# A change to a kernel

A Trainium2 kernel in Tile. Each change is traced through the code before it is run; then its result is given, and at the end why.

## The inputs

From the reference program:

~~~python
D_MODEL = 1024
BATCH = 1
SEQ = 512
DEPTH = 2
MEM_LEN = 256
MIX_WIDTH = D_MODEL
A_WIDTH = MIX_WIDTH // 2
HGRN_HEAD_DIM = 128
HGRN_HEADS = A_WIDTH // HGRN_HEAD_DIM
HGRN_CHUNK = 64
B_WIDTH = MIX_WIDTH - A_WIDTH
CONV_WIDTH = 31
C_WIDTH = MIX_WIDTH // 2
MOBA_HEAD_DIM = 64
MOBA_HEADS = C_WIDTH // MOBA_HEAD_DIM
MOBA_BLOCK = 256
MOBA_TOPK = 3
MOBA_QCHUNK = 64
D_WIDTH = MIX_WIDTH - C_WIDTH
SGU_CHUNK = 128
SGU_GROUPS = 4
SGU_GROUP_DIM = D_WIDTH // SGU_GROUPS
XA_HEADS = 4
XA_HEAD_DIM = D_MODEL // XA_HEADS
FFN_HIDDEN = ((-(-8 * D_MODEL // 3) + 255) // 256) * 256
EVEN_IN = 4 * A_WIDTH + 2 * B_WIDTH
ODD_IN = 3 * C_WIDTH + 2 * D_WIDTH
N_EVEN = (DEPTH + 1) // 2
N_ODD = DEPTH // 2
EPS = 1e-6
kernel_name = 'hybrid_hgrn2_conv_moba_sgu_trunk'
_first_inputs = setup_inputs
_narrow_inputs = setup_inputs
~~~

The reference program's inputs, by name, type and shape:

~~~text
x: float32 [1, 512, 1024]
mem: float32 [1, 256, 1024]
norm_mix: float32 [2, 1024]
norm_xattn: float32 [2, 1024]
norm_ffn: float32 [2, 1024]
mem_norm: float32 [1024]
final_norm: float32 [1024]
w_in_ab: float32 [1, 1024, 3072]
w_out_ab: float32 [1, 1024, 1024]
hgrn_lower_bounds: float32 [3, 512]
hgrn_out_norm: float32 [1, 512]
conv_dw_w: float32 [1, 31, 512]
conv_dw_b: float32 [1, 512]
conv_ln_g: float32 [1, 512]
conv_ln_b: float32 [1, 512]
w_in_cd: float32 [1, 1024, 2560]
w_out_cd: float32 [1, 1024, 1024]
sgu_ln_g: float32 [1, 512]
sgu_ln_b: float32 [1, 512]
sgu_w: float32 [1, 4, 128, 128]
sgu_b: float32 [1, 4, 128]
xa_wq: float32 [2, 1024, 1024]
xa_wkv: float32 [2, 1024, 2048]
xa_wo: float32 [2, 1024, 1024]
ffn_w_in: float32 [2, 1024, 5632]
ffn_w_out: float32 [2, 2816, 1024]
~~~

## The kernel

This version passes the check below. Parts that the changes do not touch are left out, as marked.

~~~python
from contextlib import ExitStack, nullcontext
import concourse.bass as bass
import concourse.tile as tile
from concourse import mybir
from concourse.masks import make_identity
from concourse._compat import with_exitstack
F32 = mybir.dt.float32
F32R = mybir.dt.float32r
I32 = mybir.dt.int32
AF = mybir.ActivationFunctionType
ALU = mybir.AluOpType
AX = mybir.AxisListType
P = 128
D = 1024
KT = D // P
T = 512
NT = T // P
MEM = 256
NM = MEM // P
FH = 2816
COLUMNS, _at = {}, 0
for _name, _n in (("norm_mix", 16), ("norm_xattn", 16), ("norm_ffn", 16), ("mem_norm", 8), ("final_norm", 8),
                  ("hgrn_out_norm", 4), ("conv_dw_b", 4), ("conv_ln_g", 4), ("conv_ln_b", 4), ("sgu_ln_g", 4),
                  ("sgu_ln_b", 4), ("conv_dw_w", 124)):
    COLUMNS[_name] = _at
    _at += _n
EPS = 1e-6
NEG = -3.0e38
SLOTS = 90
RAW_AHEAD = 8
SPLIT_AHEAD = 4
SPLIT_AHEAD_S = 6
SUM_AHEAD = 3
RAW_LIVE = 20
WARM = 2
POOL_CONV = 2
POOL_TAP = 1.8
DVE_TAP = 1.0
Z_LAG = 4
MOBA_S = 1.3
MOBA_T = 1.75
MOBA_LAG = 4
MOBA_AHEAD = 2
HGRN_LAG = 0
XA_Q = 1.5
XA_PV = 2.5
MOBA_O = 0.5
MOBA_PV = 3
SUM_LAG = 5.5
A_CONV = -100
A_Z = -50
A_HGRN = 100
A_MEM = -100
A_NORM = 100
class Inert:
    def __getattr__(self, name):
        return self
    def __call__(self, *args, **kwargs):
        return self
    def __getitem__(self, key):
        return self
class _Joined:
    def __init__(self, a, b):
        self.a, self.b = a, b
    def __len__(self):
        return len(self.a) + len(self.b)
    def __getitem__(self, k):
        if isinstance(k, slice):
            return (self.a + self.b)[k]
        return self.a[k] if k < len(self.a) else self.b[k - len(self.a)]
    def __iter__(self):
        return iter(self.a + self.b)
    def __contains__(self, x):
        return x in self.a or x in self.b
class Trunk:
    def __init__(self, ctx, tc, a, out, units=None):
        self.a, self.out = a, out
        self.dry = units is None
        self.units = [] if self.dry else units
        self.loads, self.raw, self.parts, self.kept = [], {}, [], {}
        self.split_at, self.load_at, self.sum_at, self.live = 0, 0, 0, 0
        self.n, self.streams, self.now, self.n_strassen = 0, [], 0.0, 0
        self.moba_done = 0
        if self.dry:
            self.nc = self.const = self.resid = self.big = self.small = Inert()
            self.psum = self.nc
            return
        self.tc, self.nc = tc, tc.nc
        pool = lambda name, bufs, **k: ctx.enter_context(tc.tile_pool(name=name, bufs=bufs, **k))
        self.const = pool("const", 1)
        self.resid = pool("resid", 1)
        self.big = pool("big", SLOTS)
        self.small = pool("small", 8)
        self.psum = pool("psum", 8, space=bass.MemoryType.PSUM)
    def uid(self, s):
        self.n += 1
        return f"{s}_{self.n}"
    def t(self, s, dt=F32):
        return self.big.tile([P, T], dt, tag="b", name=self.uid(s))
    def pair(self, s):
        return self.t(s + "h", F32R), self.t(s + "l", F32R)
    def ps(self, s):
        return self.psum.tile([P, 512], F32, tag="p", name=self.uid(s))
    def sm(self, s, n, dt=F32):
        return self.small.tile([P, n], dt, tag=f"s{n}", name=self.uid(s))
    def ahead(self, n):
        return nullcontext() if self.dry or not n else self.tc.high_priority(offset=n)
    def weave(self, stream, wait=0, ahead=0):
        self.streams.append([stream, self.now + wait, ahead])
    def tick(self, us):
        self.now += us
        for s in list(self.streams):
            if s[1] <= self.now:
                try:
                    with self.ahead(s[2]):
                        s[1] = self.now + (next(s[0]) or 0)
                except StopIteration:
                    self.streams.remove(s)
    def until(self, done):
        while not done():
            self.tick(0.5)
    def mm3(self, out, lhs, rhs, start, stop):
        seq = ((lhs[0], rhs[0]), (lhs[0], rhs[1]), (lhs[1], rhs[0]))
        for i, (w, x) in enumerate(seq):
            self.nc.tensor.matmul(out, lhsT=w, rhs=x, start=start and i == 0, stop=stop and i == 2,
                                  skip_group_check=True)
    def mm(self, out, lhs, rhs, start=True, stop=True):
        self.nc.tensor.matmul(out, lhsT=lhs, rhs=rhs, start=start, stop=stop, skip_group_check=True)
    def transpose(self, out, src):
        self.nc.tensor.transpose(out, src, self.ident)
    def his(self, *splits):
        for src, (hi, lo) in splits:
            self.nc.scalar.activation(hi, src, AF.Copy)
    def los(self, *splits):
        for src, (hi, lo) in splits:
            self.nc.vector.tensor_sub(lo, src, hi.bitcast(F32))
    def gain_his(self, *splits):
        for src, g, (hi, lo) in splits:
            self.nc.scalar.activation(hi, src, AF.Copy, scale=g)
    def gain_los(self, *splits):
        for src, g, (hi, lo) in splits:
            self.nc.vector.scalar_tensor_tensor(lo, src, g, hi.bitcast(F32), op0=ALU.mult, op1=ALU.subtract)
    def loads_of(self, i):
        item = self.units[i]
        if item[0] == "p":
            return [(i, item[1:])]
        _, unit, q, j, w, ca, cb, width = item
        names = {1: ("11",), 2: ("21",), 6: ("12", "22")}.get(q, ())
        return [((unit, n, j), (w, 2 * j + (n[0] == "2"), 1, cb if n[1] == "2" else ca, width)) for n in names]
    def load_units(self, ahead):
        while self.load_at < len(self.loads) and self.live < ahead:
            key, (w, k0, nk, c0, ncol) = self.loads[self.load_at]
            self.load_at += 1
            self.live += 1
            raw = self.t("wr")
            self.nc.sync.dma_start(raw[:, :nk * ncol].rearrange("p (k c) -> p k c", k=nk),
                                   w[k0 * P:(k0 + nk) * P, c0:c0 + ncol].rearrange("(k p) c -> p k c", p=P))
            self.raw[key] = raw
    def sums(self, i):
        item = self.units[i]
        if item[0] == "p":
            return
        _, unit, q, j, _, _, _, n = item
        nc, at = self.nc, lambda name: self.raw[unit, name, j][:, :n]
        if q in (6, 4):
            self.finish_of(self.raw[unit, "11" if q == 6 else "21", j])
        if q == 6:
            nc.vector.tensor_add(at("11"), at("11"), at("12"))
            self.raw[unit, "6", j] = self.t("w6")
            nc.vector.tensor_add(at("6"), at("11"), at("22"))
        if q == 7:
            nc.gpsimd.tensor_add(at("12"), at("12"), at("22"))
        if q == 4:
            nc.vector.tensor_add(at("21"), at("21"), at("6"))
    def sum_ahead(self, n):
        while self.sum_at < min(n, len(self.units)):
            self.load_for(self.sum_at)
            self.sums(self.sum_at)
            self.sum_at += 1
    def source(self, i):
        item = self.units[i]
        if item[0] == "p":
            self.live -= 1
            return self.raw.pop(i), item[3] * item[5]
        _, unit, q, j, _, _, _, n = item
        at = lambda name: self.raw[unit, name, j]
        if q == 6:
            return at("6"), n
        last = {5: "11", 7: "12", 4: "21", 3: "22"}.get(q)
        if last:
            self.live -= 1
            return self.raw.pop((unit, last, j)), n
        return at({1: "11", 2: "21"}[q]), n
    def first_loads(self, n):
        if not self.dry:
            if not self.loads:
                self.loads = [x for i in range(len(self.units)) for x in self.loads_of(i)]
            self.load_units(n)
    def load_for(self, i):
        while any(key not in self.raw for key, _ in self.loads_of(i)):
            self.load_units(self.live + 1)
    def split_next(self):
        item = self.units[self.split_at]
        self.load_for(self.split_at)
        self.sum_ahead(self.split_at + 1)
        raw, n = self.source(self.split_at)
        self.split_at += 1
        hi, lo = self.pair("w")
        self.his((raw[:, :n], (hi[:, :n], lo[:, :n])))
        self.parts.append([item, hi, lo, raw, n])
    def block(self, item):
        if self.dry:
            self.units.append(item)
            return self.nc, self.nc
        if not self.loads:
            self.loads = [x for i in range(len(self.units)) for x in self.loads_of(i)]
        s = item[0] == "s"
        self.load_units(RAW_LIVE if s else RAW_AHEAD)
        while not self.parts:
            self.split_next()
            self.finish_split()
        got, hi, lo, raw, n = self.parts.pop(0)
        if raw is not None:
            self.los((raw[:, :n], (hi[:, :n], lo[:, :n])))
        assert got[2 if s else 2:] == item[2:], (got, item)
        while self.split_at < len(self.units) and len(self.parts) < (SPLIT_AHEAD_S if s else SPLIT_AHEAD):
            self.split_next()
        if s and self.units[min(self.split_at + SUM_AHEAD, len(self.units) - 1)][0] == "s":
            self.sum_ahead(self.split_at + SUM_AHEAD)
        self.load_units(RAW_LIVE if s else RAW_AHEAD)
        return hi, lo
    def finish_of(self, raw):
        for part in self.parts:
            item, hi, lo, r, n = part
            if r is raw:
                self.los((r[:, :n], (hi[:, :n], lo[:, :n])))
                part[3] = None
    def unit(self, w, k0, nk, c0, ncol):
        hi, lo = self.block(("p", w, k0, nk, c0, ncol))
        shape = lambda x: x if self.dry else x[:, :nk * ncol].rearrange("p (k c) -> p k c", k=nk)
        return shape(hi), shape(lo)
    def finish_split(self):
        for part in self.parts:
            item, hi, lo, raw, n = part
            if raw is not None:
                self.los((raw[:, :n], (hi[:, :n], lo[:, :n])))
                part[3] = None
                return
    def proj_t(self, w, c0, acts, n=T, k0=0, order=None, accs=None, stop=True, size=2):
        begin = accs is None
        if begin:
            accs = [self.ps("pt") for _ in range(2)]
        groups = []
        for k in order or range(len(acts)):
            if groups and len(groups[-1]) < size and groups[-1][-1] == k - 1:
                groups[-1].append(k)
            else:
                groups.append([k])
        for gi, g in enumerate(groups):
            hi, lo = self.unit(w, k0 + g[0], len(g), c0, 256)
            for m in range(2):
                for i, k in enumerate(g):
                    s = slice(m * P, (m + 1) * P)
                    self.mm3(accs[m][:, :n], (hi[:, i, s], lo[:, i, s]), acts[k],
                             start=begin and gi == 0 and i == 0,
                             stop=stop and gi == len(groups) - 1 and i == len(g) - 1)
                    self.finish_split()
                    self.tick(3 * n / 2400)
        return accs
    def proj_tok(self, w, c0, acts, nt=NT):
        accs = [self.ps("pk") for _ in range(nt)]
        for k, (xh, xl) in enumerate(acts):
            hi, lo = self.unit(w, k, 1, c0, 512)
            for t in range(nt):
                s = slice(t * P, (t + 1) * P)
                self.mm3(accs[t], (xh[:, s], xl[:, s]), (hi[:, 0], lo[:, 0]), start=k == 0, stop=k == len(acts) - 1)
                self.finish_split()
                self.tick(0.65)
        return accs
# ... lines 280 to 296 left out
            for p in range(2):
                done(q, p, banks[home, p])
    def constants(self):
        nc, a, c = self.nc, self.a, self.const
        self.zeros = self.t("zeros")
        nc.vector.memset(self.zeros, 0.0)
        self.ident = c.tile([P, P], F32, name="ident")
        if not self.dry:
            make_identity(nc, self.ident)
        def ones(name, v, n):
            o = c.tile([P, n], F32, name=name)
            nc.vector.memset(o, v)
            return o
        self.o1024 = ones("o1024", 1.0 / 1024, 1)
        self.o512 = ones("o512", 1.0 / 512, P)
        self.o128 = ones("o128", 1.0 / 128, 1)
        self.mhalf = ones("mhalf", -0.5, 4)
        cols = a["columns"]
        self.cols = c.tile([P, cols.shape[1]], F32, name="cols")
        nc.scalar.dma_start(self.cols, cols)
        self.cw = self.cols[:, COLUMNS["conv_dw_w"]:]
    def vcol(self, name, k):
        i = COLUMNS[name] + k
        return self.cols[:, i:i + 1]
    def masks(self):
        g, c = self.nc.gpsimd, self.const
        self.tri = c.tile([P, 4, P], F32, name="tri")
        g.memset(self.tri, 1.0)
        g.affine_select(out=self.tri, in_=self.tri, compare_op=ALU.is_ge, fill=0.0, base=0,
                        pattern=[[0, 4], [1, P]], channel_multiplier=-1)
        g.memset(self.tri[0:64, :, 64:128], 0.0)
        self.rev = c.tile([P, P], F32, name="rev")
        g.memset(self.rev, 1.0)
        g.affine_select(out=self.rev, in_=self.rev, compare_op=ALU.is_ge, fill=0.0, base=-1,
                        pattern=[[-1, P]], channel_multiplier=1)
        g.memset(self.rev[64:128, 0:64], 0.0)
        self.causal = c.tile([P, T], F32, name="causal")
        g.memset(self.causal, 0.0)
        g.affine_select(out=self.causal, in_=self.causal, compare_op=ALU.is_ge, fill=NEG, base=T - P,
                        pattern=[[-1, T]], channel_multiplier=1)
    def lower_bound(self):
        nc = self.nc
        hb = [self.t("hb") for _ in range(3)]
        for i in range(3):
            nc.sync.dma_start(hb[i], self.a["hgrn_lower_bounds"][0 + i].partition_broadcast(P))
        m = self.t("hm")
        yield 12
        nc.vector.tensor_max(m, hb[0], hb[1])
        nc.vector.tensor_max(m, m, hb[2])
        for i in range(3):
            nc.vector.tensor_sub(hb[i], hb[i], m)
        yield 3
        for i in range(3):
            nc.scalar.activation(hb[i], hb[i], AF.Exp)
        yield 3
        nc.vector.tensor_add(m, hb[0], hb[1])
        nc.vector.tensor_add(m, m, hb[2])
        yield 1
        for i in range(4):
            s = slice(i * P, (i + 1) * P)
            nc.vector.reciprocal(m[:, s], m[:, s])
            yield 1
        nc.vector.tensor_mul(hb[0], hb[0], m)
        nc.vector.tensor_scalar(hb[1], hb[0], -1.0, 1.0, op0=ALU.mult, op1=ALU.add)
        self.lb, self.oml = hb[0], hb[1]
    def tok_rstd(self, ms, n, s):
        e, r = self.sm(s + "e", 4), self.sm(s + "r", 4)
        self.nc.vector.tensor_scalar(e[:, :n], ms, EPS, None, op0=ALU.add)
        self.nc.gpsimd.tensor_tensor(r[:, :n], e[:, :n], self.mhalf[:, :n], op=ALU.pow)
        return r
    def spread(self, r, n=NT):
        ps = self.ps("spread")
        for t in range(n):
            self.transpose(ps[:, t * P:(t + 1) * P], r[:, t:t + 1].to_broadcast([P, P]))
        return ps
    def colsum_tok(self, srcs, ones, n=NT):
        ps = self.ps("cst")
        for i, src in enumerate(srcs):
            for t in range(n):
                self.mm(ps[:, t:t + 1], src[:, t * P:(t + 1) * P], ones[:, :1], start=i == 0 and t == 0,
                        stop=i == len(srcs) - 1)
        return ps
    def square(self, k):
        nc = self.nc
        if self.ssum is None:
            self.ssum = self.t("ssum")
            nc.scalar.activation(self.ssum, self.x[k], AF.Square)
        else:
            sq = self.t("sq")
            nc.scalar.activation(sq, self.x[k], AF.Square)
            nc.gpsimd.tensor_add(self.ssum, self.ssum, sq)
    def new_x(self):
        self.xg, self.ssum = [None] * KT, None
        self.xc = [None] * 4
    def x_norm(self, every=True):
        self.r = self.rb = None
        yield SUM_LAG
        r = self.tok_rstd(self.colsum_tok([self.ssum], self.o1024)[:, :NT], NT, "xn")
        if every:
            yield 2
            ps = self.spread(r)
            rb = self.t("rb")
            self.nc.vector.tensor_copy(rb, ps)
            self.rb = rb
        self.r = r
    def load_x(self):
        nc = self.nc
        self.xpair = [self.resid.tile([P, 2, T], F32, name=f"x{k}", tag=f"x{k}") for k in range(KT // 2)]
# ... lines 405 to 415 left out
        for k in range(0, KT, 2):
            parts = []
            for i in (k, k + 1):
                self.xg[i] = self.pair("xg")
                parts.append((self.x[i], self.vcol("norm_mix", i), self.xg[i]))
            self.gain_his(*parts)
            self.gain_los(*parts)
        def squares():
            for k in range(KT):
                self.square(k)
                yield 1.2
            self.weave(self.x_norm(), 2.5, A_NORM)
# ... lines 428 to 430 left out
    def out_proj(self, w, acts, g, order=None, k0=0, partial=False, late=None):
# ... lines 432 to 435 left out
        def done(mp, accs):
# ... lines 437 to 445 left out
            elif g is not None:
                parts = []
                for k in pairs:
                    self.xg[k] = self.pair("xg")
                    parts.append((self.x[k], self.vcol(g[0], g[1] * KT + k), self.xg[k]))
                self.gain_his(*parts)
# ... lines 452 to 470 left out
    def combine(self, mp, g):
        nc = self.nc
        a, b = slice(0, T // 2), slice(T // 2, T)
        g0, g1, c = self.t("g0"), self.t("g1"), self.t("c56")
        for i, f in enumerate((g0, g1)):
            k = 2 * mp + i
            nc.scalar.activation(f, self.x[k], AF.Copy, scale=self.vcol(g[0], g[1] * KT + k))
        if mp % 2 == 0:
            self.c3 = self.t("c3"), self.pair("a3")
        c3, p3 = self.c3
        h = b if mp % 2 else a
        nc.vector.tensor_sub(c[:, a], g0[:, b], g1[:, b])
        nc.vector.tensor_sub(g0[:, b], g0[:, a], g0[:, b])
        nc.gpsimd.tensor_sub(c[:, b], c[:, a], g0[:, a])
        nc.gpsimd.tensor_add(c3[:, h], g1[:, a], c[:, b])
        pairs = [self.pair("xc") for _ in range(3)]
        splits = list(zip((g0, g1, c), pairs)) + [(c3[:, h], tuple(x[:, h] for x in p3))]
        self.his(*splits)
        self.los(*splits)
        part = lambda pr, s: tuple(x[:, s] for x in pr)
        self.xc[mp] = {1: part(pairs[0], a), 7: part(pairs[0], b), 2: part(pairs[1], a), 4: part(pairs[1], b),
                       5: part(pairs[2], a), 6: part(pairs[2], b), 3: part(p3, h)}
    def mem_prep(self):
        nc = self.nc
        self.mem = None
        mt = [self.t("mem") for _ in range(KT // 2)]
        halves = [slice(i * MEM, (i + 1) * MEM) for i in range(2)]
        for kp in range(KT // 2):
            nc.scalar.dma_start(mt[kp].rearrange("p (k m) -> p k m", k=2),
                                self.a["mem"][2 * kp * P:(2 * kp + 2) * P, :].rearrange("(k p) m -> p k m", p=P))
        yield 6
        sqs = [self.t("msq") for _ in range(KT // 2)]
        for kp in range(KT // 2):
            nc.scalar.activation(sqs[kp], mt[kp], AF.Square)
            if kp:
                nc.gpsimd.tensor_add(sqs[0], sqs[0], sqs[kp])
            yield 1
        acts = []
        for kp in range(KT // 2):
            hi, lo = self.pair("mg")
            parts = [(mt[kp][:, s], self.vcol("mem_norm", 2 * kp + i), (hi[:, s], lo[:, s]))
                     for i, s in enumerate(halves)]
            self.gain_his(*parts)
            yield 1
            self.gain_los(*parts)
            acts += [p[2] for p in parts]
            yield 1
        r = self.tok_rstd(self.colsum_tok([sqs[0][:, s] for s in halves], self.o1024, NM)[:, :NM], NM, "mr")
        yield 4
        rm = self.const.tile([P, NM], F32, name="rm")
        nc.vector.tensor_copy(rm, r[:, :NM])
        rmb = self.const.tile([P, MEM], F32, name="rmb")
        nc.vector.tensor_copy(rmb, self.spread(rm, NM)[:, :MEM])
        self.mem, self.mem_r = acts, (rm, rmb)
    def mem_again(self):
        nc = self.nc
        self.mem = None
        halves = [slice(i * MEM, (i + 1) * MEM) for i in range(2)]
        acts = []
        for kp in range(KT // 2):
            mt = self.t("mem")
            nc.scalar.dma_start(mt.rearrange("p (k m) -> p k m", k=2),
                                self.a["mem"][2 * kp * P:(2 * kp + 2) * P, :].rearrange("(k p) m -> p k m", p=P))
            yield 4
            hi, lo = self.pair("mg")
            parts = [(mt[:, s], self.vcol("mem_norm", 2 * kp + i), (hi[:, s], lo[:, s]))
                     for i, s in enumerate(halves)]
            self.gain_his(*parts)
            yield 1
            self.gain_los(*parts)
            acts += [p[2] for p in parts]
            yield 1
        self.mem = acts
    def mem_kv(self, l):
        nc = self.nc
        w = self.a["xa_wkv"][l]
        self.until(lambda: self.mem is not None)
        acts, (rm, rmb) = self.mem, self.mem_r
        kT = []
        for hp in range(KT // 2):
            accs = self.proj_t(w, hp * 256, acts, n=MEM)
            hi, lo = self.pair("kT")
            f = self.t("kf")
            ss = [slice(i * MEM, (i + 1) * MEM) for i in range(2)]
            for i in range(2):
                nc.vector.tensor_mul(f[:, ss[i]], accs[i][:, :MEM], rmb)
            self.his((f, (hi, lo)))
            self.los((f, (hi, lo)))
            kT += [(hi[:, s], lo[:, s]) for s in ss]
        v = [[None] * 2 for _ in range(NM)]
        for half in range(2):
            accs = self.proj_tok(w, D + half * 512, acts, nt=NM)
            parts = []
            for t in range(NM):
                v[t][half] = self.pair("vx")
                parts.append((accs[t], rm[:, t:t + 1], v[t][half]))
            self.gain_his(*parts)
            self.gain_los(*parts)
        self.kv = kT, v
    def cross_head(self, h, q, rs, nrs, o):
        nc = self.nc
        kT, v = self.kv
        halves = [slice(i * MEM, (i + 1) * MEM) for i in range(2)]
        ps = []
        def norm(p, su):
            ri = self.sm("ri", 2)
            nc.vector.reciprocal(ri, su)
            for i, s in enumerate(halves):
                nc.gpsimd.tensor_scalar(p[:, s], p[:, s], ri[:, i:i + 1], 1.0, op0=ALU.mult, op1=ALU.mult)
            ps.append(p)
        for tp in range(NT // 2):
            sc = self.ps("sc")
            for i in range(2):
                ts = slice((2 * tp + i) * P, (2 * tp + i + 1) * P)
                for k in range(2):
                    self.mm3(sc[:, halves[i]], (q[k][0][:, ts], q[k][1][:, ts]), kT[2 * h + k],
                             start=k == 0, stop=k == 1)
            mx, nb, su = (self.sm(s, 2) for s in ("mx", "nb", "su"))
            nc.vector.reduce_max(mx, sc.rearrange("p (a b) -> p a b", a=2), axis=AX.X)
            nc.vector.tensor_mul(nb, mx, nrs[:, 2 * tp:2 * tp + 2])
            p = self.t("p")
            for i, s in enumerate(halves):
                nc.scalar.activation(p[:, s], sc[:, s], AF.Exp, bias=nb[:, i:i + 1],
                                     scale=rs[:, 2 * tp + i:2 * tp + i + 1], accum_out=su[:, i:i + 1])
            yield 1.3
            norm(p, su)
        yield 1.5
        pt = [self.ps("pt") for _ in range(NM)]
        for tp in range(NT // 2):
            for i in range(2):
                for m in range(NM):
                    t = 2 * tp + i
                    self.transpose(pt[m][:, t * P:(t + 1) * P], ps[tp][:, i * MEM + m * P:i * MEM + (m + 1) * P])
            if tp == 0:
                yield 0.5
        pT = [self.pair("pT") for _ in range(NM)]
        splits = [(pt[m], pT[m]) for m in range(NM)]
        self.his(*splits)
# ... lines 609 to 612 left out
        for e in range(2):
            c = h * 256 + e * P
            half, cs = c // 512, slice(c % 512, c % 512 + P)
            for m in range(NM):
                self.mm3(ac[e], (v[m][half][0][:, cs], v[m][half][1][:, cs]), pT[m], start=m == 0, stop=m == NM - 1)
            if e == 0:
                yield 0
        out = [self.pair("o") for _ in range(2)]
        splits = [(ac[e], out[e]) for e in range(2)]
        self.his(*splits)
# ... lines 623 to 625 left out
    def cross(self, l):
# ... lines 627 to 630 left out
        for h in range(4):
            accs = self.proj_t(wq, h * 256, self.xg)
            q = [self.pair("q") for _ in range(2)]
            splits = [(accs[i], q[i]) for i in range(2)]
            self.his(*splits)
# ... lines 636 to 643 left out
    def ffn_unit(self, w, c, width, h):
        nc = self.nc
        xc, n = self.xc, width
        late, held = [], {}
        def done(q, p, bank):
            late.append((q, p, bank))
            if q != 1:
                self.until(lambda: self.r is not None)
            if self.r is not None:
                flush()
        def flush():
            for q, p, bank in late:
                evict(q, p, bank[:, :n])
            late.clear()
        def evict(q, p, bank):
# ... lines 659 to 672 left out
            elif q == 4:
                s = self.t("fs")[:, :n]
                nc.vector.scalar_tensor_tensor(s, bank, r2, held[7, p], op0=ALU.mult, op1=ALU.add)
                nc.scalar.activation(s, s, AF.Silu)
                nc.gpsimd.tensor_mul(h[p + 2], h[p + 2], s)
            else:
                h[p] = self.t("fh")[:, :n]
                nc.vector.scalar_tensor_tensor(h[p], bank, r1, held[6, p], op0=ALU.mult, op1=ALU.subtract)
                nc.gpsimd.tensor_mul(h[p], h[p], held[2, p])
        self.strassen(w, c, FH + c, width, xc, done)
    def hidden(self, h, nk, out):
        for k in range(nk):
            ps = self.ps("ht")
            for t in range(NT):
                self.transpose(ps[:, t * P:(t + 1) * P], h[t][:, k * P:(k + 1) * P])
            pr = self.pair("h")
            self.his((ps, pr))
            yield 1
            self.los((ps, pr))
            out[k] = pr
            yield 1.5
# ... lines 694 to 710 left out
    def conv(self, i, c, out):
# ... lines 712 to 716 left out
        for s in range(1, 31):
            if i < POOL_CONV:
                m = self.t("cm")
                nc.scalar.activation(m[:, s:], c[:, :T - s], AF.Copy, scale=wk(30 - s))
                nc.gpsimd.tensor_add(o[:, s:], o[:, s:], m[:, s:])
            else:
                nc.vector.scalar_tensor_tensor(o[:, s:], c[:, :T - s], wk(30 - s), o[:, s:],
# ... lines 724 to 728 left out
    def convs(self, c, out, which):
        for i in which:
            while c[i] is None:
                yield 0
            yield from self.conv(i, c[i], out)
    def conv_norm(self, cv, o):
# ... lines 735 to 749 left out
        for i in range(4):
            sqs.append(self.t("csq"))
            nc.scalar.activation(sqs[i], cv[i], AF.Square)
            if i:
                nc.gpsimd.tensor_add(sqs[0], sqs[0], sqs[i])
        yield 6
        r = self.tok_rstd(self.colsum_tok(sqs[:1], self.o512)[:, :NT], NT, "cn")
# ... lines 757 to 760 left out
        for i in range(4):
            nc.vector.tensor_mul(cv[i], cv[i], rb)
            splits.append((cv[i], self.pair("ob")))
        yield 1
        for i in range(4):
# ... lines 766 to 769 left out
        for i in range(4):
            self.los(splits[i])
            o[4 + i] = splits[i][1]
            yield 0
    def hgrn_head(self, h, q, sg, lnf, kf, kd, v, out):
        nc = self.nc
        hs = slice(h * P, (h + 1) * P)
        am = self.t("am")
        nc.gpsimd.memset(am, 0.0)
        cum = self.ps("cum")
        for t in range(NT):
# ... lines 781 to 789 left out
        at = [banks[n % 2][:, (n // 2) * P:(n // 2 + 1) * P] for n in range(7)]
        for n in range(7):
            half = slice(64 * (n % 2), 64 * (n % 2) + 64)
            self.mm(at[n], kd[n // 2][half, hs], v[n // 2][half, hs])
        nc.vector.tensor_mul(en, kfT, en)
        nc.vector.tensor_mul(q, q, ep)
# ... lines 796 to 828 left out
        nc.vector.tensor_mul(o, o, ps)
        pr = self.pair("oa")
        self.his((o, pr))
        yield 1
        self.los((o, pr))
        out[h] = pr
    def mixer0(self):
# ... lines 836 to 841 left out
        for cp in range(2):
            bb = self.proj_t(w, 2560 + cp * 256, xg, size=2)
            if cp == 0:
                aa = self.proj_t(w, 2048, xg)
                self.until(lambda: self.rb is not None)
                self.weave(self.mem_prep(), 0, A_MEM)
            s = [self.t("gb") for _ in range(2)]
            for i in range(2):
                nc.vector.tensor_mul(s[i], bb[i], self.rb)
                nc.scalar.activation(s[i], s[i], AF.Sigmoid)
            if cp:
                aa = self.proj_t(w, 2048 + cp * 256, xg)
            for i in range(2):
                c = self.t("c")
                nc.vector.tensor_mul(c, aa[i], self.rb)
                nc.vector.tensor_mul(c, c, s[i])
                cv[2 * cp + i] = c
        ff = self.proj_tok(w, 512, xg)
        kf = [self.t("f") for _ in range(NT)]
        for t in range(NT):
            nc.scalar.activation(kf[t], ff[t], AF.Sigmoid, scale=self.r[:, t:t + 1])
        lnf, kd, v = [], [], []
        def gates():
            for t in range(NT):
                nc.vector.tensor_mul(kf[t], kf[t], self.oml)
                nc.vector.tensor_add(kf[t], kf[t], self.lb)
                yield 1
            for t in range(NT):
                lnf.append(self.t("lnf"))
                nc.scalar.activation(lnf[t], kf[t], AF.Ln)
            yield 2.6
            for t in range(NT):
                nc.vector.tensor_scalar(kf[t], kf[t], -1.0, 1.0, op0=ALU.mult, op1=ALU.add)
            for t in range(NT):
                ps = self.ps("rev")
                self.mm(ps, self.rev, lnf[t])
                k = self.t("kd")
                nc.scalar.activation(k, ps, AF.Exp)
                yield 1.3
                nc.vector.tensor_mul(k, k, kf[t])
                kd.append(k)
        self.until(lambda: self.lb is not None)
        self.weave(gates(), 1)
        ii = self.proj_tok(w, 1024, xg)
        for t in range(NT):
            vt = self.t("v")
            nc.scalar.activation(vt, ii[t], AF.Copy, scale=self.r[:, t:t + 1])
            v.append(vt)
        o = [None] * KT
        for hp in range(2):
            gg = self.proj_t(w, 1536 + hp * 256, xg)
            sg, q = [], []
            for i in range(2):
                g = self.t("sg")
                nc.vector.tensor_mul(g, gg[i], self.rb)
                nc.scalar.activation(g, g, AF.Silu)
                sg.append(g)
            qq = self.proj_t(w, hp * 256, xg)
            for i in range(2):
                g = self.t("hq")
                nc.vector.tensor_mul(g, qq[i], self.rb)
                nc.scalar.activation(g, g, AF.Silu)
                q.append(g)
            self.until(lambda: len(kd) == NT)
            for i in range(2):
                self.weave(self.hgrn_head(2 * hp + i, q[i], sg[i], lnf, kf, kd, v, o), HGRN_LAG * i, A_HGRN)
        self.weave(self.conv_norm(cvo, o))
        self.mem_kv(0)
        self.until(lambda: None not in o[:4])
        self.out_proj(self.a["w_out_ab"][0], o, ("norm_xattn", 0), late=4)
    def moba_scores(self, q, k, rs, nrs, p):
        nc = self.nc
        def norm(pt, n, su):
            ri = self.sm("mri", 1)
            nc.vector.reciprocal(ri, su)
            nc.gpsimd.tensor_scalar(pt[:, :n], pt[:, :n], ri, 1.0, op0=ALU.mult, op1=ALU.mult)
        for h in range(8):
            while q[h // 2] is None or h - self.moba_done > MOBA_AHEAD:
# ... lines 920 to 924 left out
            for t in range(NT):
# ... lines 926 to 931 left out
                mx, nb, su = (self.sm(s, 1) for s in ("mmx", "mnb", "msu"))
                nc.vector.tensor_tensor_reduce(out=ps[:, :n], in0=ps[:, :n], in1=self.causal[:, T - n:], op0=ALU.add,
                                               op1=ALU.max, scale=1.0, scalar=NEG, accum_out=mx)
                nc.vector.tensor_mul(nb, mx, nrs[:, t:t + 1])
                pt = self.t("mp")
# ... lines 937 to 941 left out
    def moba(self, p, v, o):
# ... lines 943 to 945 left out
        for h in range(8):
# ... lines 947 to 956 left out
            for b, js in enumerate(((0,), (1, 3), (2,))):
# ... lines 958 to 964 left out
                self.los(*splits)
                hi, lo = self.pair("mpT")
                splits = [(ps[:, :n], (hi[:, :n], lo[:, :n]))]
                self.his(*splits)
# ... lines 969 to 982 left out
            if e == 0:
                f = self.t("mo")
            g, sides = self.t("mg"), (slice(0, 64), slice(64, 128))
            nc.scalar.copy(g[sides[e]], ac[sides[1 - e]])
            yield MOBA_O
            nc.vector.tensor_add(f[sides[e]], ac[sides[e]], g[sides[e]])
            if e:
                pr = self.pair("oc")
                self.his((f, pr))
                yield 1
                self.los((f, pr))
                o[h // 2] = pr
    def stack_v(self, v, half):
        vz = self.t("vz", F32R)
        both = vz.rearrange("p (h i d) -> p h i d", h=4, i=2)
        fs = v[:, half * 256:(half + 1) * 256].rearrange("p (h d) -> p h d", h=4)
        self.nc.scalar.activation(both[:, :, 0], fs, AF.Copy)
        self.nc.vector.tensor_sub(both[:, :, 1], fs, both[:, :, 0].bitcast(F32))
        return vz
    def sgu_constants(self):
        nc, a = self.nc, self.a
        self.sgu = None
        sbb, ws, ones = self.t("sbb"), self.t("ws"), self.t("ones")
        nc.gpsimd.dma_start(sbb, a["sgu_b"][0].rearrange("g t -> (g t)").partition_broadcast(P))
        g4 = ws.rearrange("p (g s) -> p g s", g=4)
        nc.gpsimd.dma_start(g4, a["sgu_w"])
        nc.gpsimd.memset(ones, 1.0)
        nc.gpsimd.affine_select(out=g4, in_=g4, compare_op=ALU.is_ge, fill=0.0, base=0,
                                pattern=[[0, 4], [1, P]], channel_multiplier=-1)
        yield 10
        ps = self.ps("sws")
        self.mm(ps, ones[:, :P], ws)
        yield 1
        for g in range(4):
            s = slice(g * P, (g + 1) * P)
            nc.vector.scalar_tensor_tensor(sbb[:, s], ps[:, s], self.vcol("sgu_ln_b", g), sbb[:, s],
                                           op0=ALU.mult, op1=ALU.add)
        self.sgu = ws, sbb
    def mixer1(self):
        nc, a = self.nc, self.a
        w = a["w_in_cd"][0]
        xg = self.xg
        self.weave(self.sgu_constants())
        self.weave(self.mem_again(), 20)
        q, k = [None] * 4, [None] * 4
        o = [None] * KT
        sides = slice(0, 64), slice(64, 128)
        def keys(pp):
            kk = self.proj_t(w, 512 + pp * 256, xg)
            self.until(lambda: self.rb is not None)
            for i in range(2):
                f = self.t("mk")
                nc.vector.tensor_mul(f, kk[i], self.rb)
                both, lo = [self.t("mkh", F32R) for _ in range(2)], self.t("mkl", F32R)
                for e, s in enumerate(sides):
                    self.his((f[s], (both[e][s], None)))
                    self.los((f[s], (both[e][s], lo[s])))
                for e, s in enumerate(sides):
                    self.his((f[s], (both[e][sides[1 - e]], None)))
                k[2 * pp + i] = both, lo
        def queries(pp):
            qq = self.proj_t(w, pp * 256, xg)
            for i in range(2):
                both = [self.t("mq", F32R) for _ in range(2)]
                splits = [(qq[i][s], (both[e][s], both[e][sides[1 - e]])) for e, s in enumerate(sides)]
                self.his(*splits)
                self.los(*splits)
                q[2 * pp + i] = both
        self.weave(self.x_norm(), 0, A_NORM)
        keys(0)
        rs, nrs = self.sm("mrs", 4), self.sm("mnrs", 4)
        nc.vector.tensor_scalar(rs, self.r, 0.125, None, op0=ALU.mult)
        nc.vector.tensor_scalar(nrs, self.r, -0.125, None, op0=ALU.mult)
        vv = self.proj_tok(w, 1024, xg)
        v = []
        for t in range(NT):
            f = self.t("mv")
            nc.scalar.activation(f, vv[t], AF.Copy, scale=self.r[:, t:t + 1])
            v.append(f)
# ... lines 1062 to 1082 left out
        def znorm():
            for t in range(NT):
# ... lines 1085 to 1090 left out
                nc.vector.tensor_scalar(e, mv.rearrange("p (g b) -> p g b", b=2)[:, :, 1], EPS, None, op0=ALU.add)
                nc.gpsimd.tensor_tensor(rz, e, self.mhalf, op=ALU.pow)
                yield 1.5
                for g in range(4):
# ... lines 1095 to 1099 left out
        def gates():
            for g in range(4):
                while not ready:
                    yield 0.5
                ws, sbb = self.sgu
                ps = self.ps("mix")
                for t in range(NT):
                    self.mm(ps[:, t * P:(t + 1) * P], zn[t][:, g * P:(g + 1) * P], ws[:, g * P:(g + 1) * P])
                yield 1
                m = self.t("m")
                nc.vector.scalar_tensor_tensor(
                    m.rearrange("p (a b) -> p a b", a=4), ps.rearrange("p (a b) -> p a b", a=4),
                    self.vcol("sgu_ln_g", g), sbb[:, None, g * P:(g + 1) * P].to_broadcast([P, 4, P]),
                    op0=ALU.mult, op1=ALU.add)
                nc.gpsimd.tensor_mul(m, m, us[g])
                pr = self.pair("od")
                self.his((m, pr))
                yield 1
# ... lines 1118 to 1124 left out
    def finish(self):
        nc = self.nc
        w, mp, acts, k0 = self.tail
        units = []
        def half(ts):
            accs = []
            for m in range(2):
                s = slice(m * P, (m + 1) * P)
                accs.append(self.ps("pt"))
                for u, k in enumerate(range(0, len(acts), 2)):
                    if u == len(units):
                        units.append(self.unit(w, k0 + k, min(2, len(acts) - k), mp * 256, 256))
                    hi, lo = units[u]
                    for i, (xh, xl) in enumerate(acts[k:k + 2]):
# ... lines 1139 to 1143 left out
        def norm(ts, accs):
# ... lines 1145 to 1156 left out
            for kp in (3, 0, 1, 2):
                for k in (2 * kp, 2 * kp + 1):
# ... lines 1159 to 1162 left out
                    elif kp < 2 and k % 2:
                        nc.gpsimd.tensor_mul(x, x, rb[:, :256])
                    else:
                        nc.vector.tensor_mul(x, x, ps[:, :256])
                nc.sync.dma_start(self.out[2 * kp * P:(2 * kp + 2) * P, ts].rearrange("(k p) t -> p k t", p=P),
                                  self.xpair[kp][:, :, ts])
        for h in range(2):
            ts = slice(h * 256, (h + 1) * 256)
            self.weave(norm(ts, half(ts)))
        self.until(lambda: not self.streams)
    def run(self):
        self.lb = None
        self.load_x()
        self.mixer0()
        self.cross(0)
        self.ffn(0)
        self.mixer1()
        self.cross(1)
        self.ffn(1)
        self.finish()
@with_exitstack
def trunk_kernel(ctx: ExitStack, tc: tile.TileContext, a, out):
    plan = Trunk(ctx, tc, a, out)
    plan.run()
    real = Trunk(ctx, tc, a, out, plan.units)
    with tc.manual_schedule(engines={tc.nc.tensor.engine}):
        real.run()
_INS = ['hgrn_lower_bounds', 'w_in_ab', 'w_out_ab', 'w_in_cd', 'w_out_cd', 'sgu_b',
        'xa_wq', 'xa_wkv', 'xa_wo', 'ffn_w_in', 'ffn_w_out']
def lay_out(inputs):
    import numpy as np
    arrays = {name: np.ascontiguousarray(inputs[name]) for name in _INS}
    arrays["x"] = np.ascontiguousarray(np.asarray(inputs["x"])[0].T)
    arrays["mem"] = np.ascontiguousarray(np.asarray(inputs["mem"])[0].T)
    arrays["columns"] = np.ascontiguousarray(
        np.concatenate([np.asarray(inputs[name]).reshape(-1, P) for name in COLUMNS]).T)
    arrays["sgu_w"] = np.ascontiguousarray(np.asarray(inputs["sgu_w"])[0].transpose(2, 0, 1))
    return arrays
def lay_back(out):
    import numpy as np
    return np.ascontiguousarray(out.T)[None]
def kernel(**inputs):
    import concourse.bacc as _bacc
    import concourse.tile as _tile
    from concourse import mybir as _mybir
    from concourse.bass_utils import run_bass_kernel_spmd as _run
    nc = _bacc.Bacc("TRN2", target_bir_lowering=False, num_devices=1)
    arrays, args = {}, {}
    for name, a in lay_out(inputs).items():
        arrays[f"in_{name}_dram"] = a
        args[name] = nc.dram_tensor(f"in_{name}_dram", a.shape, _mybir.dt.from_np(a.dtype), kind="ExternalInput").ap()
    out = nc.dram_tensor("out_0_dram", (D, T), _mybir.dt.float32, kind="ExternalOutput").ap()
# ... lines 1215 to 1219 left out
~~~

## The check

Each version is built for the chip and then run in the instruction-level simulator with its race detector on. The run must end, and the outputs must be finite and agree with the reference within bounds. A version can fail by a data race, a semaphore race, a deadlock, NaN or inf, wrong values, a read of memory that it has not written, or a refusal by the build. The simulator fills memory that was never written with NaN and refuses most reads of bytes that still belong to an earlier tile. Tile gives a tile its slot at its first write; tiles of one tag take their slots in the order in which the code first writes them, while other ready work may be reordered; a deadlock over slots is found when the kernel is built. The race detector takes semaphore waits and drains, with what follows from them, as order. Queue order serves between TensorE's matmuls and transposes, except in the row-tile case below; on another engine it does not order a compute instruction's write after an earlier compute instruction's read, whatever the distance. It also counts as data races, when nothing orders them, two engines on one PSUM bank and 32-partition quadrant, reads included; two matmuls from different row tiles of one tiling mode into one bank and quadrant; and two Pool instructions in which different Q7 cores both read or both write the same 16 partitions, the cores being counted from each operand's start partition. A wait on an engine's compute instruction covers its earlier compute instructions. Most reads of SBUF or PSUM bytes last written under another tensor's name are refused, padding included.

## Change 1, to the kernel above

~~~diff
--- before.py
+++ after.py
@@ -26,7 +26,9 @@
     _at += _n
 EPS = 1e-6
 NEG = -3.0e38
-SLOTS = 90
+SLOTS = 52
+RAW_SLOTS = 24
+SPLIT_SLOTS = 14
 RAW_AHEAD = 8
 SPLIT_AHEAD = 4
 SPLIT_AHEAD_S = 6
@@ -82,7 +84,7 @@
         self.n, self.streams, self.now, self.n_strassen = 0, [], 0.0, 0
         self.moba_done = 0
         if self.dry:
-            self.nc = self.const = self.resid = self.big = self.small = Inert()
+            self.nc = self.const = self.resid = self.big = self.wraw = self.wsplit = self.small = Inert()
             self.psum = self.nc
             return
         self.tc, self.nc = tc, tc.nc
@@ -90,6 +92,8 @@
         self.const = pool("const", 1)
         self.resid = pool("resid", 1)
         self.big = pool("big", SLOTS)
+        self.wraw = pool("wraw", RAW_SLOTS)
+        self.wsplit = pool("wsplit", SPLIT_SLOTS)
         self.small = pool("small", 8)
         self.psum = pool("psum", 8, space=bass.MemoryType.PSUM)
     def uid(self, s):
@@ -99,6 +103,8 @@
         return self.big.tile([P, T], dt, tag="b", name=self.uid(s))
     def pair(self, s):
         return self.t(s + "h", F32R), self.t(s + "l", F32R)
+    def w(self, s, dt=F32):
+        return self.wraw.tile([P, T], dt, tag="wr", name=self.uid(s))
     def ps(self, s):
         return self.psum.tile([P, 512], F32, tag="p", name=self.uid(s))
     def sm(self, s, n, dt=F32):
@@ -152,7 +158,7 @@
             key, (w, k0, nk, c0, ncol) = self.loads[self.load_at]
             self.load_at += 1
             self.live += 1
-            raw = self.t("wr")
+            raw = self.w("wr")
             self.nc.sync.dma_start(raw[:, :nk * ncol].rearrange("p (k c) -> p k c", k=nk),
                                    w[k0 * P:(k0 + nk) * P, c0:c0 + ncol].rearrange("(k p) c -> p k c", p=P))
             self.raw[key] = raw
@@ -166,7 +172,7 @@
             self.finish_of(self.raw[unit, "11" if q == 6 else "21", j])
         if q == 6:
             nc.vector.tensor_add(at("11"), at("11"), at("12"))
-            self.raw[unit, "6", j] = self.t("w6")
+            self.raw[unit, "6", j] = self.w("w6")
             nc.vector.tensor_add(at("6"), at("11"), at("22"))
         if q == 7:
             nc.gpsimd.tensor_add(at("12"), at("12"), at("22"))
@@ -205,7 +211,7 @@
         self.sum_ahead(self.split_at + 1)
         raw, n = self.source(self.split_at)
         self.split_at += 1
-        hi, lo = self.pair("w")
+        hi, lo = [self.wsplit.tile([P, T], F32R, tag="ws", name=self.uid("w" + x)) for x in "hl"]
         self.his((raw[:, :n], (hi[:, :n], lo[:, :n])))
         self.parts.append([item, hi, lo, raw, n])
     def block(self, item):
@@ -549,7 +555,7 @@
         kT = []
         for hp in range(KT // 2):
             accs = self.proj_t(w, hp * 256, acts, n=MEM)
-            hi, lo = self.pair("kT")
+            hi, lo = [self.w("kT" + x, F32R) for x in "hl"]
             f = self.t("kf")
             ss = [slice(i * MEM, (i + 1) * MEM) for i in range(2)]
             for i in range(2):
@@ -562,7 +568,7 @@
             accs = self.proj_tok(w, D + half * 512, acts, nt=NM)
             parts = []
             for t in range(NM):
-                v[t][half] = self.pair("vx")
+                v[t][half] = [self.w("vx" + x, F32R) for x in "hl"]
                 parts.append((accs[t], rm[:, t:t + 1], v[t][half]))
             self.gain_his(*parts)
             self.gain_los(*parts)
~~~

### Trace

1. The hunks in order:
   - Constants: `SLOTS` goes from 90 to 52, and `RAW_SLOTS = 24` and `SPLIT_SLOTS = 14` are new.
   - Dry branch: `wraw` and `wsplit` become `Inert`.
   - Pools: two new SBUF pools are opened.
   - New method `w`: an F32 (or given dtype) `[P, T]` tile, tag "wr".
   - `load_units`: the raw weight tile moves from "b" to "wr".
   - `sums`: "w6" moves to "wr".
   - `split_next`: hi and lo move to tag "ws" in `wsplit`.
   - `mem_kv`: kT (4 pairs, 8 tiles) and vx (2 by 2 pairs, 8 tiles) move to "wr" as F32R.

2. Space. A `[128, 512]` four-byte tile takes 2048 bytes per partition. Before: 90 × 2048 = 184320 bytes. After: (52 + 24 + 14) × 2048 = 184320. The total is unchanged, so no space refusal follows.

3. Names and operands. In the dry pass `self.w(...)` calls `Inert.tile`, and the two-element lists unpack as the tuples did. `gain_his` unpacks `(hi, lo)` from a list, and `v[m][half][0]` indexes it. In `mem_kv` the local `w` does not hide `self.w`. F32 and F32R under one tag have one size. Every moved tile is still written by the same instruction under its own handle before its reads: raw by the DMA, hi by `his`, lo by `los`, kT by `his`/`los`. No unwritten read arises.

4. Does "ws" with 14 slots block? In `block` the current part is popped, then parts are refilled while `len(self.parts) < 6` (4 for "p"). The live set is one current pair plus six ahead: 7 × 2 = 14. The pair before that has its matmuls earlier in the code, so its release waits on nothing later. For printed callers such as `proj_t`, which take "p" units, it is five pairs, 10 tiles, and fits. `finish` keeps `units` across both halves, two slots each; fourteen acts would fill the pool, and the length of `acts` is set in lines left out. That place stays undecided.

5. Does "wr" with 24 slots block in a Strassen unit? `self.live` is capped at 20, and "w6" adds one per j. For `KT / 2` = 4 values of j the total is 24. A raw already passed by `source` has left `live` but still awaits its `los`, giving 25 or more. A load then waits for that `los`, which reads an already loaded raw and an existing hi and writes a "ws" tile. It needs no later "wr" tile, so the wait ends.

6. Does "wr" block with kv? 16 kv tiles plus `RAW_AHEAD` = 8 is 24, again plus a pending `los`. The same argument releases it. After the last head the kv reads precede the 20-deep Strassen loads in matmul order, as far as the printed lines show. This place closes.

7. Now "b", cut to 52. Formerly weights and activations shared 90 slots: in a "p" phase the weights took about 8 raws plus 5 pairs, so some 70 slots could serve activations. Now at most 52 can, with idle weight slots unusable. The question is whether any point needs more.

8. `mixer0`, at the second `sg` write for hp = 1 (after `gg`, before `qq`). Tiles already written with readers still to come in the code:
   - `xg`, eight pairs: 16, read by `qq`.
   - `kf`, `lnf`, `kd`, `v`: 4 each, 16, all passed to heads 2 and 3, not yet woven.
   - `mg` from `mem_prep`, woven at cp = 0 and some 20 us long: 8, read by `mem_kv(0)`.
   - `rb`: 1. The two `sg`: 2.
   - conv outputs, read by `conv_norm`, woven later: up to 4, plus any unfinished `c`.

   That is 43, and 47 with all conv outputs. Heads 0 and 1 add either `sg` and `q` (4) with their temporaries (`am` and those named `en`, `ep`, `kfT`), or two finished `oa` pairs (4). The sum is 51 at the finished end and past 52 while a head or conv still runs. The exact temporaries are in lines left out.

9. `mixer1`, during a projection that still reads `xg` after keys and queries. `xg` is 16. `queries` leaves `both`, 2 tiles per pair of heads: 8. `keys` leaves `both` and `lo`, 3 each: 12. `stack_v` leaves one `vz` per token tile of the half in work (4), beside the 4 `mv` while the other half is still to be stacked. `sgu` is 2, `mem_again` leaves `mg` 8, `rb` is 1. The sum is 51 to 55 before a score tile `mp` (one per token tile, several heads under `MOBA_AHEAD = 2`), `us`, `zn` or an `oc` pair. The order of the SGU projections is in lines left out, but `mg` persists until the later `mem_kv`, and moba consumes `q` and `k` only by writing new "b" tiles.

10. Does an overcommit resolve itself? Tiles of one tag take slots in code order. If 52 holders wait for readers coming later, the readers of at least one of them must be able to run without a further "b" slot. `xg` is freed only by the later matmuls, and the TensorE order is fixed by `manual_schedule`, so they stand behind transposes and score matmuls whose operands are later "b" tiles. `kd` and `v` are freed only by heads 2 and 3, which first write `am`. `q` and `k` are freed only after `mp` and `mpT` tiles are written. `mg` is freed only by `mem_kv`, which first writes `kf`. Each holder waits on a first write queued behind the blocked one, so the wait closes on itself.

11. FFN, briefly. `combine` leaves 6 tiles per mp plus two shared pairs: 28. With 24 raws and 14 splits the old 90 left 24, and the new 52 also leaves 24, so this phase loses little. The cut falls on the mixers.

12. Weighing. Bytes, names and writers close, and the weight pools close in the printed paths. The activation pool is the weak place: steps 8 and 9 put long-lived tiles at about 52 before running temporaries, and step 10 shows them unable to release one another. The forecast is a slot deadlock found at build; the remaining doubt comes from left-out lines that set exact live ranges.

Verdict before the run: it deadlocks (chance of passing: 21 in 100).

### Result

The version deadlocked.

~~~text
DeadlockException: Deadlock detected!
Tile ep_306_1377 (needed by I-1380, InstActivation from kernel.py::793) is waiting for a slot of tag 'b' of pool 'big' (bufs=52); all of that tag's slots are held by am_303_1365, c_87_410, cv_156_669, cv_225_1013, cv_239_1063, cv_93_425, en_307_1378, f_193_878, f_194_879, f_195_880, f_196_881, hq_296_1348, hq_297_1351, kd_223_1002, kd_227_1019, kd_233_1040, kd_235_1052, lnf_214_964, lnf_215_966, lnf_216_968, lnf_217_970, mgh_125_556, mgh_131_583, mgh_138_613, mgh_144_640, mgl_126_557, mgl_132_584, mgl_139_614, mgl_145_641, rb_83_399, sg_274_1241, sg_275_1244, v_250_1131, v_251_1133, v_252_1135 [cut]
Tile wh_354_1588 (needed by I-1590, InstActivation from kernel.py::139) is waiting for a slot of tag 'ws' of pool 'wsplit' (bufs=14); all of that tag's slots are held by wh_283_1276, wh_287_1299, wh_291_1323, wh_300_1356, wh_318_1431, wh_327_1473, wh_333_1506, wl_284_1277, wl_288_1300, wl_292_1324, wl_301_1357, wl_319_1432, wl_328_1474, wl_334_1507.
Tile kv_317_1421 (needed by I-1423, InstMatmult from kernel.py::134) is waiting for a slot of tag 'p' of pool 'psum' (bufs=8); all of that tag's slots are held by cum_304_1367, cum_309_1383, kfT_310_1388, kv_314_1409, kv_315_1410, kv_316_1420, pt_298_1354, pt_299_1355.
If the tiles on a line above must be live at the same time, raise bufs= for their tag or give some of them another tag.
  line 1221, in kernel: with _tile.TileContext(nc) as tc:
~~~

## Trying a fix

Steps 8 and 10 found it. `ep_306_1377` waits in `big` (52); 35 holders are printed, the rest cut. `kd`, `v` and `mg` outlast the blocked head; eight live `xg` pairs likely make the 17 cut names. `wr` has sixteen slots beyond `RAW_AHEAD`; step 9's `xg` needs the same cure.

~~~diff
--- before.py
+++ after.py
@@ -157,4 +157,6 @@
         while self.load_at < len(self.loads) and self.live < ahead:
             key, (w, k0, nk, c0, ncol) = self.loads[self.load_at]
+            if ahead == RAW_LIVE and self.live >= RAW_AHEAD and isinstance(key, int):
+                break
             self.load_at += 1
             self.live += 1
@@ -423,5 +425,5 @@
             parts = []
             for i in (k, k + 1):
-                self.xg[i] = self.pair("xg")
+                self.xg[i] = [self.w("xg" + x, F32R) for x in "hl"]
                 parts.append((self.x[i], self.vcol("norm_mix", i), self.xg[i]))
             self.gain_his(*parts)
@@ -453,5 +455,8 @@
                 parts = []
                 for k in pairs:
-                    self.xg[k] = self.pair("xg")
+                    if g[0] == "norm_mix":
+                        self.xg[k] = [self.w("xg" + x, F32R) for x in "hl"]
+                    else:
+                        self.xg[k] = self.pair("xg")
                     parts.append((self.x[k], self.vcol(g[0], g[1] * KT + k), self.xg[k]))
                 self.gain_his(*parts)
~~~

Sixteen `big` slots come free in each mixer, and the byte total is unchanged. In `wr`, 16 `xg` tiles plus 8 raws make 24; the break stops a Strassen phase from loading 20 plain weights ahead of the mixer's `xg`. In `mixer0` the `xg` readers precede `mem_kv`. The risk is left-out code: `mem_kv(1)` may start before the last `xg` read, or a later phase may need more than 52. Passing is somewhat likelier than not. Chance of passing: 62 in 100.

The patched version passed the check.

The run confirms the set of three hunks as a cure, for the check; the patched version was not run on a chip. No run tested a hunk alone. Eight `xg` pairs are 16 tiles, not 17; the other cut name is most likely the fourth `v`, of which three are printed. The `norm_mix` branch and the `break` rest on left-out calls of `out_proj`, so neither is proven needed. The patch gives up plain-weight loads beyond `RAW_AHEAD` during Strassen units and a raw pool free of mixer activations.

## Why change 1 failed

Slots of one tag go out in code order, so a blocked first write holds back every later one of its tag; the check's description gives this rule. If the holders' last readers stand behind that write, no slot comes free. Before the change, one pool of 90 served weights and activations, and weight slots idle in the mixers carried the peak.

On a chip. The build stops while the instructions are being ordered, so no program exists and nothing reaches a chip.

The trace in hindsight. The forecast was right. Steps 8 and 10 decided it. One detail of step 8 proves false: it lists `kfT` among the temporaries that take "b" slots, and the message shows `kfT_310` in pool 'psum'; the sums 43, 47 and 51 do not include it. The sums 184320, 43, 47, 28 and 51 to 55 recount correctly.

Step 8 chose the point after `gg` at hp = 1; the build stopped earlier, in the first head of hp = 0, with no `oa` among the printed holders. The allocation of `en`, `ep` and `kfT` is left out; the message now shows `en` and `ep` as tiles of `big`. Step 9's `mixer1` peak was not reached in the failing version, so it stays unproven there.

The doubt over `finish` in step 4 is settled by the patched version, which keeps `SPLIT_SLOTS = 14` and builds.

To carry over. When one shared pool is split, take for each new pool the first writes of each tag in code order, and count at each one the tiles already written whose last reader cannot run before that write. They must leave a slot for it.
